# A change to a kernel

A Trainium2 kernel in raw Bass. Each change is traced through the code before it is run; then its result is given, and at the end why.

## The inputs

From the reference program:

~~~python
D_MODEL = 1024
BATCH = 1
SEQ = 512
DEPTH = 2
N_A = DEPTH // 2
N_B = DEPTH - N_A
CONV_WIDTH = 3
N_HEADS = 8
HEAD_DIM = 64
V_DIM = 2 * HEAD_DIM
D_FF = 4 * D_MODEL
Q_BLOCK = 128
EPS = 1e-6
NEG_INF = -1e30
kernel_name = "yoco_shortconv_diffattn_trunk"
_drawn_inputs = setup_inputs
def setup_inputs(seed: int = 0) -> dict:
    key = jax.random.key(seed)
    ks = jax.random.split(key, 24)
    f32 = jnp.float32
    def nrm(k, shape, scale):
        return jax.random.normal(k, shape, f32) * scale
    def gain(k, shape):
        return 1.0 + 0.02 * jax.random.normal(k, shape, f32)
    D = D_MODEL
    return {
        "x": jax.random.normal(ks[0], (BATCH, SEQ, D), f32),
        "a_norm": gain(ks[1], (N_A, D)),
        "a_w_in": nrm(ks[2], (N_A, D, 3 * D), D ** -0.5),
        "a_conv": nrm(ks[3], (N_A, CONV_WIDTH, D), CONV_WIDTH ** -0.5),
        "a_w_out": nrm(ks[4], (N_A, D, D), D ** -0.5),
        "kv_norm": gain(ks[5], (D,)),
        "w_kv": nrm(ks[6], (D, N_HEADS * 2 * HEAD_DIM + N_HEADS * V_DIM), D ** -0.5),
        "k_norm": gain(ks[7], (HEAD_DIM,)),
        "b_norm": gain(ks[8], (N_B, D)),
        "w_q": nrm(ks[9], (N_B, D, N_HEADS * 2 * HEAD_DIM), D ** -0.5),
        "q_norm": gain(ks[10], (N_B, HEAD_DIM)),
        "lam_q1": nrm(ks[11], (N_B, HEAD_DIM), 0.1),
        "lam_k1": nrm(ks[12], (N_B, HEAD_DIM), 0.1),
        "lam_q2": nrm(ks[13], (N_B, HEAD_DIM), 0.1),
        "lam_k2": nrm(ks[14], (N_B, HEAD_DIM), 0.1),
        "sub_norm": gain(ks[15], (N_B, V_DIM)),
        "w_o": nrm(ks[16], (N_B, N_HEADS * V_DIM, D), (N_HEADS * V_DIM) ** -0.5),
        "mlp_norm": gain(ks[17], (DEPTH, D)),
        "w_up": nrm(ks[18], (DEPTH, D, D_FF), D ** -0.5),
        "w_down": nrm(ks[19], (DEPTH, D_FF, D), D_FF ** -0.5),
    }
def setup_inputs(seed=0):
    import zlib
    import numpy as np
    out = dict(_drawn_inputs(seed))
    spreads = {}
    factors = {'kv_norm': 6.849,
     'k_norm': 8.0,
     'b_norm': 8.0,
     'q_norm': 8.0,
     'lam_k1': 3.357,
     'lam_q2': 3.85,
     'lam_k2': 5.641,
     'sub_norm': 8.0,
     'mlp_norm': 2.83}
    for name, (base, spread) in spreads.items():
        noise = np.random.default_rng([zlib.crc32(name.encode()), seed]).standard_normal(out[name].shape)
        drawn = base * np.exp(spread * noise) if base else spread * noise
        out[name] = __import__('jax').numpy.asarray(drawn.astype(out[name].dtype))
    for name, factor in factors.items():
        out[name] = (out[name] * factor).astype(out[name].dtype)
    return out
~~~

## The kernel

This version passes the check below. Parts that the changes do not touch are left out, as marked.

~~~python
import math
from contextlib import ExitStack
import concourse.bass as bass
from concourse import mybir
F32 = mybir.dt.float32
F32R = mybir.dt.float32r
BF16 = mybir.dt.bfloat16
ALU = mybir.AluOpType
ACT = mybir.ActivationFunctionType
AX_X = mybir.AxisListType.X
P = 128
T = 512
TB = T // P
D = 1024
KC = D // P
NQ = 4
H = 8
HD = 64
EPS = 1e-6
NEG = -1e30
LAM_INIT = 0.8 - 0.6 * math.exp(-0.3 * 1)
SLAB = 1024
N_PAR = 12
RAW = 2
RING = 4
AHEAD = 2
ACC = 4
BC, STAT = 6, 7
B_AT, B_O, B_T, B_Q = 4, 5, 6, 7
KV_BANKS = 6
Q_BANK = (4, 5, 0, 1, B_Q, B_Q, B_Q, B_Q)
QT_BANK = (B_T, B_O, B_T, B_O, B_T, B_T, B_T, B_T)
STEPS = 4 * H
WO_FILL = {(3, 1): (0,), (3, 2): (1,), (4, 1): (2,), (5, 1): (3,), (6, 1): (4,), (7, 1): (5,)}
WO_EARLY = {(2, 3): 0, (3, 3): 1, (4, 2): 2, (5, 2): 3}
K_T_AFTER = 7
X_BANK = (4, 5, 6, 7, 2, 3, 4, 5)
WO_BANK = (B_Q, 1, 2, 3, 0, 1, 2, 3)
WO_SPLITS = ((4, 5), (), (6,), (7,), (), (), (8,), (), (9,))
N_IN, N_OUT = 24, 8
S_IN = 0
S_OUT = S_IN + N_IN
S_MLP0 = S_OUT + N_OUT
S_KV = S_MLP0 + NQ * 16
S_Q = S_KV + 16
S_WO = S_Q + H
S_MLP1 = S_WO + 8
S_END = S_MLP1 + NQ * 16
U_IN, U_OUT, U_MLP0, U_KV, U_WO, U_MLP1 = 0, 24, 32, 96, 112, 120
I_A, I_Z, I_M0, I_KV, I_Q, I_O, I_M1 = range(7)
NORM_A, NORM_M0, NORM_B, NORM_M1 = range(4)
def slot(n):
    return n % RING
def freed(n):
    return n - RING + 1 if n >= RING else 0
def at_start(i):
    return isinstance(i, int) and i == 0
def build(nc, x, a_norm, a_w_in, a_conv, a_w_out, kv_norm, w_kv, k_norm, b_norm, w_q, q_norm,
          lam_q1, lam_k1, lam_q2, lam_k2, sub_norm, w_o, mlp_norm, w_up, w_down, out):
    with ExitStack() as ctx:
        def sb(name, shape, dt=F32):
            return ctx.enter_context(nc.sbuf_tensor(name, shape, dt))
        def sem(name):
            return ctx.enter_context(nc.semaphore(name))
        xT = sb("xT", [P, KC, T])
        h1 = sb("h1", [P, 2, KC, T], F32R)
        h2 = sb("h2", [P, 2, KC, T], F32R)
        ah = sb("ah", [P, 16, T], F32R)
        kv = sb("kv", [P, 16, T])
        w_raw = sb("w_raw", [P, RAW, SLAB])
        w_hi = sb("w_hi", [P, RING, SLAB], F32R)
        w_lo = sb("w_lo", [P, RING, SLAB], F32R)
        rB = sb("rB", [P, T])
        work = sb("work", [P, 4096])
        sqsum = work[:, 3584:4096]
        ident = sb("ident", [P, P])
        identb = sb("identb", [P, P], BF16)
# ... lines 78 to 102 left out
        ps = ctx.enter_context(nc.psum_tensor("ps", [P, 8, T], F32))
        g_a, g_m0, g_m1, g_kv, g_b = range(5)
        mix = [work[:, i * T:(i + 1) * T] for i in range(7)]
        U0 = 2 * T
        sqb = [work[:, 6 * T - 1024 + i * T:6 * T - 1024 + (i + 1) * T] for i in range(2)]
        p_buf = [kv[:, 2 * i:2 * i + 2, :] for i in range(2)]
        a_buf = [kv[:, 4 + i, :] for i in range(2)]
        a_T = [work[:, (6 + i) * T:(7 + i) * T] for i in range(2)]
        q_raw = [kv[:, c, :] for c in (6, 7, 4, 5, 6, 7, 6, 7)]
        q_sq = [work[:, i * T:(i + 1) * T] for i in range(2)]
        q_nrm = [work[:, (4 + i) * T:(5 + i) * T] for i in range(2)]
        v_all = kv[:, 8:16, :].rearrange("p a b -> p (a b)").rearrange("p (t f) -> p t f", t=TB)
        x_tok = kv[:, 0:8, :].rearrange("p a b -> p (a b)").rearrange("p (t f) -> p t f", t=TB)
        k_tok = [[kv[:, 4 * g:4 * g + 4, t * P:(t + 1) * P] for t in range(TB)] for g in range(2)]
        k_sq = [work[:, i * T:(i + 1) * T] for i in range(2)]
        o_sb, o_sq = work[:, 2 * T:3 * T], work[:, 3 * T:4 * T]
        h_of = [h1, h2, h1, h2, h1, h2, h1]
        s_x = [sem(f"s_x{c2}") for c2 in range(KC // 2)]
        s_w0 = sem("s_w0")
        s_w0hi = sem("s_w0hi")
        s_w0lo = sem("s_w0lo")
        s_gain_a = sem("s_gain_a")
        s_conv = sem("s_conv")
        s_par = sem("s_par")
        s_raw = [sem(f"s_raw{i}") for i in range(RAW)]
        s_whi = sem("s_whi")
        s_wlo = sem("s_wlo")
        s_used = sem("s_used")
        s_acc = sem("s_acc")
# ... lines 132 to 136 left out
        s_lo = sem("s_lo")
# ... lines 138 to 143 left out
        s_rB = sem("s_rB")
# ... lines 145 to 166 left out
        s_S = sem("s_S")
# ... lines 168 to 171 left out
        s_T = sem("s_T")
        s_ev = sem("s_ev")
        s_pv = sem("s_pv")
        s_oc = sem("s_oc")
        s_ost = sem("s_ost")
        s_oms = sem("s_oms")
        s_ors = sem("s_ors")
        s_on = sem("s_on")
        s_oT = sem("s_oT")
        s_fT = sem("s_fT")
        s_fc = sem("s_fc")
        s_out = sem("s_out")
        win_d = a_w_in.rearrange("l (k p) c -> p (l k) c", p=P)
        wout_d = a_w_out.rearrange("l (k p) c -> p (l k) c", p=P)
        wkv_d = w_kv.rearrange("(k p) c -> p k c", p=P)
        wq_d = w_q.rearrange("l (k p) c -> p (l k) c", p=P)
        wo_d = w_o.rearrange("l (k p) c -> p (l k) c", p=P)
        up_d = [w_up[l].rearrange("(k p) c -> p k c", p=P) for l in range(2)]
        dn_d = [w_down[l].rearrange("(k p) c -> p k c", p=P) for l in range(2)]
        out_d = out.rearrange("b (t p) d -> p (b t) d", p=P)
# ... lines 192 to 194 left out
        def _(sp):
            def load(n, src, off=0):
                if n >= RAW:
                    sp.wait_ge(s_wlo, off + n - RAW + 1)
                dst = w_raw[:, n % RAW, :].rearrange("p (k c) -> p k c", k=src.shape[1])
                sp.dma_start(dst, src).then_inc(s_raw[n % RAW], 16)
            def small(dst, src):
                sp.dma_start(dst, src).then_inc(s_par, 16)
            def cols(w, c):
                return w[:, :, c * P:(c + 1) * P]
            def load_x(c2):
                two = slice(c2 * 2 * P, (c2 + 1) * 2 * P)
                sp.dma_start(x_tok[:, :, two], x_d[:, :, two]).then_inc(s_x[c2], 16)
            load_x(0)
            sp.dma_start(w_raw[:, 0, 0:4 * P].rearrange("p (k c) -> p k c", k=4),
                         win_d[:, 0:4, KC * P:(KC + 1) * P]).then_inc(s_w0, 16)
            load_x(1)
            sp.dma_start(w_raw[:, 0, 4 * P:8 * P].rearrange("p (k c) -> p k c", k=4),
                         win_d[:, 4:8, KC * P:(KC + 1) * P]).then_inc(s_raw[0], 16)
            load_x(2)
            load_x(3)
            for j in range(KC):
                for i, part in enumerate((1, 2, 0)):
                    if j or i:
                        load(S_IN + 3 * j + i, cols(win_d, part * KC + j))
                    if j == 0 and i == 2:
                        with nc.allow_non_contiguous_dma(reason="conv taps: one float a feature"):
                            sp.dma_start(conv[:, :, :], a_conv.rearrange("l w (k p) -> p (l w) k", p=P)).then_inc(s_conv, 16)
                if j == 2:
                    with nc.allow_non_contiguous_dma(reason="gains: one float a feature"):
# ... lines 225 to 236 left out
            for m in range(KC):
                load(S_OUT + m, cols(wout_d, m))
            def mlp(layer, base):
                with sp.Fori(0, NQ) as q:
                    for j in range(8):
                        load(base + j, up_d[layer][:, :, bass.ds(q * D + j * P, P)], q * 16)
                    for m in range(8):
                        load(base + 8 + m, dn_d[layer][:, bass.ds(q * KC, KC), m * P:(m + 1) * P], q * 16)
            mlp(0, S_MLP0)
            for n in range(16):
                g, kk = n // 4, n % 4
                load(S_KV + n, wkv_d[:, 2 * kk:2 * kk + 2, g * T:(g + 1) * T])
            for n in range(8):
                g, kk = n // 4, n % 4
                load(S_Q + n, wq_d[:, 2 * kk:2 * kk + 2, g * T:(g + 1) * T])
            for m in range(KC):
                load(S_WO + m, cols(wo_d, m))
            mlp(1, S_MLP1)
            for m in range(KC):
                sp.wait_ge(s_fc, m + 1)
                sp.dma_start(out_d[:, :, m * P:(m + 1) * P],
                             kv[:, m, :].rearrange("p (t c) -> p t c", t=TB)).then_inc(s_out, 16)
            sp.wait_ge(s_out, 16 * KC)
        @block.gpsimd
        def _(pool):
            nc.gpsimd.memset(ident[:], 0.0).then_inc(s_zero, 1)
            nc.gpsimd.memset(maskb[:], 0.0).then_inc(s_zero, 1)
            pool.wait_ge(s_zero, 2)
            nc.gpsimd.affine_select(out=ident[:], in_=ident[:], compare_op=ALU.not_equal, fill=1.0, base=0,
                                    pattern=[[-1, P]], channel_multiplier=1).then_inc(s_zero, 1)
            nc.gpsimd.affine_select(out=maskb[:], in_=maskb[:], compare_op=ALU.is_ge, fill=NEG, base=0,
                                    pattern=[[-1, P]], channel_multiplier=1).then_inc(s_zero, 1)
            nc.gpsimd.memset(mhalf[:], -0.5).then_inc(s_zero, 1)
            def norm(i):
                if i > NORM_A:
                    pool.wait_ge(s_nst, i)
                    nc.gpsimd.memset(sqsum, 0.0).then_inc(s_zero, 1)
                    pool.wait_ge(s_zero, 5 + i)
                    for m in range(KC):
                        pool.wait_ge(s_sq, 8 * i + m + 1)
                        nc.gpsimd.tensor_tensor(sqsum, sqsum, sqb[m % 2], ALU.add).then_inc(s_add, 1)
                        pool.wait_ge(s_add, 8 * i + m + 1)
                pool.wait_ge(s_nms, i + 1)
                nc.gpsimd.tensor_tensor(rcol[:, i, :], nms[:, i, :], mhalf[:, 0:TB], ALU.pow).then_inc(s_nrc, 1)
            norm(NORM_A)
            norm(NORM_M0)
            norm(NORM_B)
            def q_power(u):
                pool.wait_ge(s_qms, u + 1)
                nc.gpsimd.tensor_tensor(qpw[:, u, :], qms[:, u, :], mhalf[:, 0:8], ALU.pow).then_inc(s_qrs, 1)
            def out_power(h):
                pool.wait_ge(s_oms, h + 1)
                if h:
                    pool.wait_ge(s_on, h)
                nc.gpsimd.tensor_tensor(ors[:], oms[:], mhalf[:, 0:TB], ALU.pow).then_inc(s_ors, 1)
            for g in range(2):
                pool.wait_ge(s_kms, g + 1)
                nc.gpsimd.tensor_tensor(k_rs[:, g, :], k_ms[:, g, :], mhalf[:], ALU.pow).then_inc(s_krs, 1)
            for u in range(5):
                q_power(u)
            for h in range(H):
                if h:
                    out_power(h - 1)
                if h < 3:
                    q_power(5 + h)
            out_power(H - 1)
            norm(NORM_M1)
        @block.tensor
        def _(pe):
            def wait_slab(n, off=0):
                pe.wait_ge(s_wlo, off + n + 1)
            def wait_acc(u, off=0):
                if u >= ACC:
                    pe.wait_ge(s_acc, off + u - ACC + 1)
            def product(bank, n, src, ks, wait_chunk=None):
                s = slot(n)
                for k in ks:
                    if wait_chunk is not None:
                        wait_chunk(k)
                    for i, (w, half) in enumerate(((w_hi, 0), (w_hi, 1), (w_lo, 0))):
                        last = nc.tensor.matmul(ps[:, bank, :], w[:, s, k * P:(k + 1) * P], src(half, k),
                                                start=(k == 0 and i == 0), stop=(k == KC - 1 and i == 2))
                return last
            def operand(i):
                return lambda half, k: h_of[i][:, half, k, :]
            def chunks_of(i):
                return lambda k: pe.wait_ge(s_lo, 8 * i + k + 1)
            def dense(n, u, i, first=False):
                wait_acc(u)
                wait_slab(n)
                product(u % ACC, n, operand(i), range(KC), chunks_of(i) if first else None).then_inc(s_used, 1)
            def norm_sums(i):
                pe.wait_ge(s_add, 8 * (i + 1))
                for t in range(TB):
                    last = nc.tensor.matmul(ps[:, STAT, 2 * t:2 * t + 2], sqsum[:, t * P:(t + 1) * P], ones2[:],
                                            start=True, stop=True)
                last.then_inc(s_nst, 1)
            def spread(bank, col, done):
                for t in range(TB):
                    last = nc.tensor.matmul(ps[:, bank, t * P:(t + 1) * P], col(t), ident[:], start=True, stop=True)
                last.then_inc(done, 1)
            def norm_spread(i):
                pe.wait_ge(s_nrc, i + 1)
                spread(BC, lambda t: rcol[:, i, t:t + 1].to_broadcast([P, P]), s_nbc)
            def transpose_x(c):
                pe.wait_ge(s_x[c // 2], 16)
                if c >= 6:
                    pe.wait_ge(s_xa, c - 5)
                    pe.wait_ge(s_lo, c - 5)
                for t in range(TB):
                    last = nc.tensor.transpose(ps[:, X_BANK[c], t * P:(t + 1) * P], x_tok[:, t, c * P:(c + 1) * P], ident[:])
                last.then_inc(s_xt, 1)
            def first_slab(k):
                if k == 0:
                    pe.wait_ge(s_w0lo, 1)
                if k == 4:
                    wait_slab(S_IN)
                return product(0, S_IN, operand(I_A), (k,), chunks_of(I_A))
# ... lines 355 to 370 left out
            for n in range(1, N_IN):
                if n in (2, 3):
                    pe.wait_ge(s_xa, n + 1)
                if n == 3:
                    wait_slab(S_IN + 3)
                    product(3, S_IN + 3, operand(I_A), range(0, 4))
                    norm_spread(NORM_A)
                    product(3, S_IN + 3, operand(I_A), range(4, KC)).then_inc(s_used, 1)
                else:
                    dense(S_IN + n, U_IN + n, I_A)
# ... lines 381 to 384 left out
            def mlp(layer, base, ubase, inp, norm):
                def quarter(q, first=False, last=False):
                    for j in range(8):
                        wait_acc(ubase + j, q * 16)
                        wait_slab(base + j, q * 16)
                        product((ubase + j) % ACC, base + j, operand(inp), range(KC),
                                chunks_of(inp) if first and j == 0 else None).then_inc(s_used, 1)
                        if first and j == 0:
                            norm_sums(norm)
                        if first and j == 1:
                            norm_spread(norm)
                    for m in range(8):
                        wait_acc(ubase + 8 + m, q * 16)
                        wait_slab(base + 8 + m, q * 16)
                        def act_chunk(k):
                            pe.wait_ge(s_alo, q * 8 + (32 * layer + k + 1))
                        product((ubase + m) % ACC, base + 8 + m, lambda half, k: ah[:, 8 * half + k, :],
                                range(KC), act_chunk if m == 0 else None).then_inc(s_used, 1)
                        if last and layer == 1 and m >= 1:
                            final(m - 1)
                    if last and layer == 1:
                        final(KC - 1)
                quarter(0, first=True)
                with pe.Fori(1, NQ - 1) as q:
                    quarter(q)
                quarter(NQ - 1, last=True)
            def final(m):
                pe.wait_ge(s_acc, U_MLP1 + 16 * (NQ - 1) + 8 + m + 1)
                if m >= 2:
                    pe.wait_ge(s_fc, m - 1)
                for t in range(TB):
                    last = nc.tensor.transpose(ps[:, BC + m % 2, t * P:(t + 1) * P], xT[:, m, t * P:(t + 1) * P], ident[:])
                last.then_inc(s_fT, 1)
            mlp(0, S_MLP0, U_MLP0, I_M0, NORM_M0)
            def transpose_k(h):
                pe.wait_ge(s_kn, TB * (h // 4 + 1))
                if h >= 2:
                    pe.wait_ge(s_kg, h - 1)
                for t in range(TB):
                    last = nc.tensor.transpose(ps[:, BC + h % 2, t * P:(t + 1) * P],
                                               kv[:, h, t * P:(t + 1) * P], ident[:])
                last.then_inc(s_kT, 1)
            for n in range(20):
# ... lines 428 to 431 left out
                for t in range(TB):
                    use = 4 * g + t
                    if kk == 0:
                        if use < ACC:
                            wait_acc(U_KV + use)
                        elif use >= KV_BANKS:
                            pe.wait_ge(s_acc, U_KV + use - KV_BANKS + 1)
                    for k2 in range(2):
                        k = 2 * kk + k2
                        if g == 0 and t == 0:
                            pe.wait_ge(s_lo, 8 * I_KV + k + 1)
                        if g == 4 and t == 0:
                            pe.wait_ge(s_lo, 8 * I_Q + k + 1)
                        for i, (half, w) in enumerate(((0, w_hi), (0, w_lo), (1, w_hi))):
                            last = nc.tensor.matmul(ps[:, use % KV_BANKS, :], tok[:, half, k, t * P:(t + 1) * P],
# ... lines 447 to 504 left out
            def weights_T(n):
                pe.wait_ge(s_at, n + 1)
                if n:
                    pe.wait_ge(s_ev, n)
                for j in range(n % 4 + 1):
                    last = nc.tensor.transpose(ps[:, B_AT, j * P:(j + 1) * P], a_buf[n % 2][:, j * P:(j + 1) * P], ident[:])
                last.then_inc(s_T, 1)
# ... lines 512 to 529 left out
            def project_out(m, ks):
                if 0 in ks:
                    wait_slab(S_WO + m)
                return product(WO_BANK[m], S_WO + m, operand(I_O), ks, chunks_of(I_O))
# ... lines 534 to 542 left out
            for n in range(STEPS):
# ... lines 544 to 552 left out
                if (h, i) == (H - 1, 2):
                    pe.wait_ge(s_exp, 2 * STEPS - 2)
                    project_out(1, range(0, 3))
                if (h, i) == (H - 1, 3):
# ... lines 557 to 563 left out
                weights_T(n)
            pe.wait_ge(s_exp, 2 * STEPS)
            project_out(1, range(5, 6))
            project_out(2, range(0, 2))
# ... lines 568 to 571 left out
                project_out(m, range(6, 7))
            out_T(H - 1)
            for m in range(ACC):
                project_out(m, range(7, 8)).then_inc(s_used, 1)
            for m in range(ACC, KC):
                if m > ACC:
                    wait_acc(U_WO + m)
                wait_slab(S_WO + m)
                product(WO_BANK[m], S_WO + m, operand(I_O), range(KC)).then_inc(s_used, 1)
            mlp(1, S_MLP1, U_MLP1, I_M1, NORM_M1)
        @block.scalar
        def _(act):
            with nc.allow_non_contiguous_dma(reason="gains: one float a feature"):
                act.dma_start(gains[:, g_a, :], a_norm.rearrange("l (k p) -> p (l k)", p=P)).then_inc(s_gain_a, 16)
            def split(n, off=0):
                act.wait_ge(s_raw[n % RAW], off * (16 // RAW) + 16 * (n // RAW + 1))
                if freed(n):
                    act.wait_ge(s_used, off + freed(n))
                nc.scalar.activation(w_hi[:, slot(n), :], w_raw[:, n % RAW, :], ACT.Copy).then_inc(s_whi, 1)
            def chunk_hi(i, m, g):
                nc.scalar.activation(h_of[i][:, 0, m, :], xT[:, m, :], ACT.Copy, scale=gains[:, g, m:m + 1]).then_inc(s_hi, 1)
            def square(i, m):
                if 8 * i + m >= 2:
                    act.wait_ge(s_add, 8 * i + m - 1)
                nc.scalar.activation(sqb[m % 2], xT[:, m, :], ACT.Square).then_inc(s_sq, 1)
            def row_scales(count):
                act.wait_ge(s_nbc, count)
                nc.scalar.activation(rB[:], ps[:, BC, :], ACT.Copy).then_inc(s_rB, 1)
            def x_hi(c):
                act.wait_ge(s_xt, c + 1)
                nc.scalar.activation(h1[:, 0, c, :], ps[:, X_BANK[c], :], ACT.Copy, scale=gains[:, g_a, c:c + 1]).then_inc(s_hi, 1)
            def x_copy(c):
                act.wait_ge(s_lo, c + 1)
                nc.scalar.activation(xT[:, c, :], ps[:, X_BANK[c], :], ACT.Copy).then_inc(s_xa, 1)
            act.wait_ge(s_cst, 1)
            nc.scalar.activation(rsum[:, 0, 0, :], ones2[:], ACT.Copy)
            act.wait_ge(s_gain_a, 16)
            x_hi(0)
            act.wait_ge(s_w0, 16)
            nc.scalar.activation(w_hi[:, 0, 0:4 * P], w_raw[:, 0, 0:4 * P], ACT.Copy).then_inc(s_w0hi, 1)
            x_hi(1)
            act.wait_ge(s_raw[0], 16)
# ... lines 614 to 650 left out
            def mlp(layer, base, ubase, count, after):
                def quarter(q, first=False, last=False):
                    for j in range(8):
                        split(base + j + AHEAD, q * 16)
                        if first and j == 1:
                            row_scales(count)
                        for jj in ((0, 1) if j == 1 else () if j == 0 else (j,)):
                            act.wait_ge(s_r, q * 8 + (32 * layer + jj + 1))
                            nc.scalar.activation(ah[:, jj, :], mix[jj % 2], ACT.Square).then_inc(s_ahi, 1)
                    for m in range(8):
                        n = base + 8 + m + AHEAD
                        if not (last and n + q * 16 >= S_END):
                            split(n, q * 16)
                        if last:
                            after(m)
                quarter(0, first=True)
                with act.Fori(1, NQ - 1) as q:
                    quarter(q)
                quarter(NQ - 1, last=True)
            def after0(m):
                act.wait_ge(s_acc, U_MLP0 + 56 + m + 1)
                chunk_hi(I_KV, m, g_kv)
                square(NORM_B, m)
# ... lines 674 to 706 left out
            def q_hi(u):
                act.wait_ge(s_qT, u + 1)
                g, t = divmod(u, 4)
                nc.scalar.activation(h2[:, 0, 4 * g:4 * g + 4, t * P:(t + 1) * P],
                                     ps[:, QT_BANK[u], :].rearrange("p (h q) -> p h q", h=4), ACT.Copy,
                                     scale=hgs[:, 0:1]).then_inc(s_qhi, 1)
# ... lines 713 to 724 left out
            def evacuate(n):
                act.wait_ge(s_T, n + 1)
                if n >= 2:
                    act.wait_ge(s_pv, n - 1)
                kw = (n % 4 + 1) * P
                nc.scalar.activation(a_T[n % 2][:, 0:kw], ps[:, B_AT, 0:kw], ACT.Copy).then_inc(s_ev, 1)
            def copy_o(h):
                act.wait_ge(s_pv, 4 * h + 4)
                if h:
                    act.wait_ge(s_oT, h)
                    act.wait_ge(s_oms, h)
                nc.scalar.activation(o_sb, ps[:, B_O, :], ACT.Copy).then_inc(s_oc, 1)
                nc.scalar.activation(o_sq, ps[:, B_O, :], ACT.Square).then_inc(s_oc, 1)
            def out_hi(h):
                act.wait_ge(s_oT, h + 1)
                nc.scalar.activation(h2[:, 0, h, :], ps[:, B_T, :], ACT.Copy, scale=hgs[:, 2:3]).then_inc(s_hi, 1)
# ... lines 741 to 769 left out
            out_hi(H - 1)
            for m in range(KC):
                for n in WO_SPLITS[m]:
                    split(S_WO + n)
                act.wait_ge(s_acc, U_WO + m + 1)
                chunk_hi(I_M1, m, g_m1)
                square(NORM_M1, m)
            for n in WO_SPLITS[KC]:
                split(S_WO + n)
            def after1(m):
                if m >= 1:
                    copy_out(m - 1)
            def copy_out(m):
                act.wait_ge(s_fT, m + 1)
                nc.scalar.activation(kv[:, m, :], ps[:, BC + m % 2, :], ACT.Copy).then_inc(s_fc, 1)
            mlp(1, S_MLP1, U_MLP1, 3, after1)
            copy_out(KC - 1)
        @block.vector
        def _(dve):
            V = nc.vector
            mixed = [0]
            def mix_step(ins):
                mixed[0] += 1
                ins.then_inc(s_mix, 1)
                dve.wait_ge(s_mix, mixed[0])
            def split(n, off=0):
                dve.wait_ge(s_whi, off + n + 1)
                V.tensor_tensor(w_lo[:, slot(n), :], w_raw[:, n % RAW, :], w_hi[:, slot(n), :].bitcast(F32),
                                ALU.subtract).then_inc(s_wlo, 1)
            def chunk_lo(i, m, g):
                dve.wait_ge(s_hi, 8 * i + m + 1)
                V.scalar_tensor_tensor(h_of[i][:, 1, m, :], xT[:, m, :], gains[:, g, m:m + 1],
                                       h_of[i][:, 0, m, :].bitcast(F32), ALU.mult, ALU.subtract).then_inc(s_lo, 1)
            def residual(n, bank, m, off=0):
                dve.wait_ge(s_used, off + n + 1)
                V.tensor_tensor(xT[:, m, :], ps[:, bank, :], xT[:, m, :], ALU.add).then_inc(s_acc, 1)
            def mean_squares(i):
                dve.wait_ge(s_nst, i + 1)
                V.tensor_scalar(nms[:, i, :], ps[:, STAT, 0:2 * TB].rearrange("p (t c) -> p t c", c=2)[:, :, 0], 1.0 / D, EPS,
                                ALU.mult, ALU.add).then_inc(s_nms, 1)
            V.memset(ones2[:], 1.0).then_inc(s_cst, 1)
            V.memset(mix[2][:, 0:2], 0.0).then_inc(s_mix, 1)
            mixed[0] += 1
            dve.wait_ge(s_zero, 3)
            V.tensor_copy(identb[:], ident[:]).then_inc(s_cst, 1)
            def x_lo(c):
                dve.wait_ge(s_hi, c + 1)
                V.scalar_tensor_tensor(h1[:, 1, c, :], ps[:, X_BANK[c], :], gains[:, g_a, c:c + 1],
                                       h1[:, 0, c, :].bitcast(F32), ALU.mult, ALU.subtract).then_inc(s_lo, 1)
# ... lines 819 to 880 left out
            def mlp(layer, base, ubase, norm, scales, after):
                def unit(j, q):
                    c = 32 * layer + j + 1
                    dve.wait_ge(s_used, q * 16 + base + j + 1)
                    if not (at_start(q) and layer == 0 and j < 2):
                        dve.wait_ge(s_ahi, q * 8 + c - 2)
                    V.scalar_tensor_tensor(mix[j % 2], ps[:, (ubase + j) % ACC, :], 0.0, rB[:], ALU.max, ALU.mult).then_inc(s_r, 1)
                    dve.wait_ge(s_r, q * 8 + c)
                    V.tensor_tensor(mix[2], mix[j % 2], mix[j % 2], ALU.mult).then_inc(s_acc, 1)
                    dve.wait_ge(s_acc, q * 16 + ubase + j + 1)
                    dve.wait_ge(s_ahi, q * 8 + c)
                    V.tensor_tensor(ah[:, 8 + j, :], mix[2], ah[:, j, :].bitcast(F32), ALU.subtract).then_inc(s_alo, 1)
                def quarter(q, first=False, last=False):
                    for j in range(8):
                        split(base + j + AHEAD, q * 16)
                        if first and j == 0:
                            mean_squares(norm)
                        if first and j == 1:
                            dve.wait_ge(s_rB, scales)
                        for jj in ((0, 1) if j == 1 else () if j == 0 else (j,)):
                            unit(jj, q)
                    for m in range(8):
                        n = base + 8 + m
                        if not (last and n + AHEAD + q * 16 >= S_END):
                            split(n + AHEAD, q * 16)
                        residual(n, (ubase + 8 + m) % ACC, m, q * 16)
                        if last:
                            after(m)
                quarter(0, first=True)
                with dve.Fori(1, NQ - 1) as q:
                    quarter(q)
                quarter(NQ - 1, last=True)
            def after0(m):
                dve.wait_ge(s_acc, U_MLP0 + 56 + m + 1)
                chunk_lo(I_KV, m, g_kv)
# ... lines 916 to 968 left out
            def q_stats(u):
                t = u % 4
                dve.wait_ge(s_qsq, 2 * u + 2)
                V.tensor_reduce(qsum[:, u % 2, :], q_sq[u % 2].rearrange("p (c d) -> p c d", d=HD), AX_X,
                                ALU.add).then_inc(s_qst, 1)
                dve.wait_ge(s_qst, u + 1)
                V.tensor_scalar(qms[:, u, :], qsum[:, u % 2, :], r2[:, t:t + 1], EPS, ALU.mult, ALU.add).then_inc(s_qms, 1)
# ... lines 976 to 984 left out
            def q_lo(u):
                g, t = divmod(u, 4)
                dve.wait_ge(s_qhi, u + 1)
                V.scalar_tensor_tensor(h2[:, 1, 4 * g:4 * g + 4, t * P:(t + 1) * P],
                                       ps[:, QT_BANK[u], :].rearrange("p (h q) -> p h q", h=4), hgs[:, 0:1],
                                       h2[:, 0, 4 * g:4 * g + 4, t * P:(t + 1) * P].bitcast(F32),
                                       ALU.mult, ALU.subtract).then_inc(s_qlo, 1)
            def row_max(m):
                b = m % 2
                kw = (m % 4 + 1) * P
                dve.wait_ge(s_S, m + 1)
                if m >= 2:
                    dve.wait_ge(s_exp, 2 * m - 2)
                V.tensor_reduce(nmax[:, b, :], ps[:, 2 * b:2 * b + 2, 0:kw], AX_X, ALU.max, negate=True).then_inc(s_mx, 1)
# ... lines 999 to 1021 left out
            def out_norm(h):
                dve.wait_ge(s_ors, h + 1)
                o_rows = o_sb.rearrange("p (t e) -> p t e", t=TB)
                V.tensor_tensor(o_rows, o_rows, ors[:].unsqueeze(2).to_broadcast([P, TB, P]), ALU.mult).then_inc(s_on, 1)
            def out_lo(h):
                dve.wait_ge(s_hi, 8 * I_O + h + 1)
                V.scalar_tensor_tensor(h2[:, 1, h, :], ps[:, B_T, :], hgs[:, 2:3], h2[:, 0, h, :].bitcast(F32),
                                       ALU.mult, ALU.subtract).then_inc(s_lo, 1)
# ... lines 1030 to 1072 left out
            out_lo(H - 1)
            for m in range(KC):
                for n in WO_SPLITS[m]:
                    split(S_WO + n)
                residual(S_WO + m, WO_BANK[m], m)
                dve.wait_ge(s_acc, U_WO + m + 1)
                chunk_lo(I_M1, m, g_m1)
            for n in WO_SPLITS[KC]:
                split(S_WO + n)
            mlp(1, S_MLP1, U_MLP1, NORM_M1, 3, lambda m: None)
_INS = ["x", "a_norm", "a_w_in", "a_conv", "a_w_out", "kv_norm", "w_kv", "k_norm", "b_norm", "w_q", "q_norm",
        "lam_q1", "lam_k1", "lam_q2", "lam_k2", "sub_norm", "w_o", "mlp_norm", "w_up", "w_down"]
def kernel(**inputs):
    import numpy as np
    import concourse.bacc as bacc
    from concourse.bass_utils import run_bass_kernel_spmd
    nc = bacc.Bacc("TRN2", target_bir_lowering=False, num_devices=1)
    arrays, args = {}, []
    for name in _INS:
        a = np.ascontiguousarray(inputs[name])
        arrays[f"in_{name}"] = a
        args.append(nc.dram_tensor(f"in_{name}", a.shape, mybir.dt.from_np(a.dtype), kind="ExternalInput").ap())
    out = nc.dram_tensor("out_x", (1, T, D), F32, kind="ExternalOutput").ap()
    build(nc, *args, out)
    r = run_bass_kernel_spmd(nc, [arrays], core_ids=[0])
    return r.results[0]["out_x"]
~~~

## The check

Each version is built for the chip and then run in the instruction-level simulator with its race detector on. The run must end, and the outputs must be finite and agree with the reference within bounds. A version can fail by a data race, a semaphore race, a deadlock, NaN or inf, wrong values, a read of memory that it has not written, or a refusal by the build. The simulator fills memory that was never written with NaN and refuses most reads of bytes that still belong to an earlier tile.

## Change 1, to the kernel above

~~~diff
--- before.py
+++ after.py
@@ -53,6 +53,14 @@
     return n % RING
 def freed(n):
     return n - RING + 1 if n >= RING else 0
+PRODUCTS = 7
+PER_Q = 8 + 2 * PRODUCTS
+RA, RB, RC = (4, 5), (6, 7), (2, 3)
+CHAIN = (RA, RC, RB, RA, RB, RA, RA)
+FRESH = (True, True, True, False, False, False, False)
+C_PART = ((0, 0), (0, 0), (1, 1), (0, 1), (0, 1), (1, 1), (1, 0))
+def entry(q, e):
+    return S_MLP1 + PER_Q * q + e
 def at_start(i):
     return isinstance(i, int) and i == 0
 def build(nc, x, a_norm, a_w_in, a_conv, a_w_out, kv_norm, w_kv, k_norm, b_norm, w_q, q_norm,
@@ -65,7 +73,9 @@
         xT = sb("xT", [P, KC, T])
         h1 = sb("h1", [P, 2, KC, T], F32R)
         h2 = sb("h2", [P, 2, KC, T], F32R)
-        ah = sb("ah", [P, 16, T], F32R)
+        with nc.sbuf_tensor("ah", [P, 16, T], F32R) as ah:
+            pass
+        b_raw = sb("b_raw", [P, 8, SLAB])
         kv = sb("kv", [P, 16, T])
         w_raw = sb("w_raw", [P, RAW, SLAB])
         w_hi = sb("w_hi", [P, RING, SLAB], F32R)
@@ -111,10 +121,19 @@
         q_raw = [kv[:, c, :] for c in (6, 7, 4, 5, 6, 7, 6, 7)]
         q_sq = [work[:, i * T:(i + 1) * T] for i in range(2)]
         q_nrm = [work[:, (4 + i) * T:(5 + i) * T] for i in range(2)]
+        t_raw = kv[:, 8:16, :].rearrange("p (s a) c -> p s (a c)", a=2)
+        q11, q21, q12, q22 = [b_raw[:, 2 * i:2 * i + 2, :] for i in range(4)]
+        t1, t2 = t_raw[:, 0:2, :], t_raw[:, 2:4, :]
+        b_src = [q11, q21, t1, t2, q22, q12, q11]
+        a_11, a_12, a_21, a_22 = [xT[:, 4 * k:4 * k + 4, t * 256:(t + 1) * 256] for t, k in ((0, 0), (0, 1), (1, 0), (1, 1))]
+        s_1, s_2, s_3 = [work[:, (2 + 2 * i) * T:(4 + 2 * i) * T].rearrange("p (k t) -> p k t", t=256) for i in range(3)]
+        a_src = [a_11, a_12, s_1, s_2, s_1, s_3, a_22]
+        a_op = [[h2[:, half, 2 * b:2 * b + 2, :].rearrange("p a (k t) -> p (a k) t", t=256) for half in range(2)] for b in range(4)]
         v_all = kv[:, 8:16, :].rearrange("p a b -> p (a b)").rearrange("p (t f) -> p t f", t=TB)
         x_tok = kv[:, 0:8, :].rearrange("p a b -> p (a b)").rearrange("p (t f) -> p t f", t=TB)
         k_tok = [[kv[:, 4 * g:4 * g + 4, t * P:(t + 1) * P] for t in range(TB)] for g in range(2)]
         k_sq = [work[:, i * T:(i + 1) * T] for i in range(2)]
+        r_up = mix[0:2]
         o_sb, o_sq = work[:, 2 * T:3 * T], work[:, 3 * T:4 * T]
         h_of = [h1, h2, h1, h2, h1, h2, h1]
         s_x = [sem(f"s_x{c2}") for c2 in range(KC // 2)]
@@ -178,6 +197,15 @@
         s_ors = sem("s_ors")
         s_on = sem("s_on")
         s_oT = sem("s_oT")
+        s_b = [sem(f"s_b{i}") for i in range(4)]
+        s_up = sem("s_up")
+        s_asq = sem("s_asq")
+        s_tsum = sem("s_tsum")
+        s_ssum = sem("s_ssum")
+        s_xhi = sem("s_xhi")
+        s_xlo = sem("s_xlo")
+        s_dp = sem("s_dp")
+        s_dv = sem("s_dv")
         s_fT = sem("s_fT")
         s_fc = sem("s_fc")
         s_out = sem("s_out")
@@ -251,11 +279,36 @@
                 load(S_Q + n, wq_d[:, 2 * kk:2 * kk + 2, g * T:(g + 1) * T])
             for m in range(KC):
                 load(S_WO + m, cols(wo_d, m))
-            mlp(1, S_MLP1)
-            for m in range(KC):
-                sp.wait_ge(s_fc, m + 1)
-                sp.dma_start(out_d[:, :, m * P:(m + 1) * P],
-                             kv[:, m, :].rearrange("p (t c) -> p t c", t=TB)).then_inc(s_out, 16)
+            def load_up(q, j):
+                n = S_MLP1 + 8 * q + j
+                if j >= 2:
+                    sp.wait_ge(s_wlo, entry(q, j - 1))
+                else:
+                    sp.wait_ge(s_wlo, entry(q - 1, 7 + j) if q else n - 1)
+                sp.dma_start(w_raw[:, n % RAW, :].rearrange("p (k c) -> p k c", k=KC),
+                             up_d[1][:, :, q * D + j * P:q * D + (j + 1) * P]).then_inc(s_raw[n % RAW], 16)
+            def load_down(q, part):
+                if q:
+                    sp.wait_ge(s_wlo, entry(q - 1, (22, 12, 20, 18)[part]))
+                k0, n0 = q * KC + 4 * (part % 2), T * (part // 2)
+                for i in range(2):
+                    sp.dma_start(b_raw[:, 2 * part + i, :].rearrange("p (k c) -> p k c", k=2),
+                                 dn_d[1][:, k0 + 2 * i:k0 + 2 * i + 2, n0:n0 + T]).then_inc(s_b[part], 16)
+            for q in range(NQ):
+                load_up(q, 0)
+                load_up(q, 1)
+                if q == 0:
+                    sp.wait_ge(s_S, STEPS)
+                for part in (1, 3, 2, 0):
+                    load_down(q, part)
+                for j in range(2, 8):
+                    load_up(q, j)
+            for p, done in ((1, 0), (4, 1), (5, 2), (6, 3)):
+                half, nh = C_PART[p]
+                for tb in range(2):
+                    t = 2 * half + tb
+                    sp.wait_ge(s_dv, 14 * (NQ - 1) + 2 * p + tb + 1)
+                    sp.dma_start(out_d[:, t, nh * T:(nh + 1) * T], x_tok[:, t, nh * T:(nh + 1) * T]).then_inc(s_out, 16)
             sp.wait_ge(s_out, 16 * KC)
         @block.gpsimd
         def _(pool):
@@ -400,21 +453,71 @@
                             pe.wait_ge(s_alo, q * 8 + (32 * layer + k + 1))
                         product((ubase + m) % ACC, base + 8 + m, lambda half, k: ah[:, 8 * half + k, :],
                                 range(KC), act_chunk if m == 0 else None).then_inc(s_used, 1)
-                        if last and layer == 1 and m >= 1:
-                            final(m - 1)
-                    if last and layer == 1:
-                        final(KC - 1)
                 quarter(0, first=True)
                 with pe.Fori(1, NQ - 1) as q:
                     quarter(q)
                 quarter(NQ - 1, last=True)
-            def final(m):
-                pe.wait_ge(s_acc, U_MLP1 + 16 * (NQ - 1) + 8 + m + 1)
+            def tokens_T(m):
                 if m >= 2:
                     pe.wait_ge(s_fc, m - 1)
                 for t in range(TB):
-                    last = nc.tensor.transpose(ps[:, BC + m % 2, t * P:(t + 1) * P], xT[:, m, t * P:(t + 1) * P], ident[:])
+                    last = nc.tensor.transpose(ps[:, RA[m % 2], t * P:(t + 1) * P], xT[:, m, t * P:(t + 1) * P], ident[:])
                 last.then_inc(s_fT, 1)
+            def up_unit(q, j):
+                v = 8 * q + j
+                if v < 4:
+                    wait_acc(U_MLP1 + v)
+                else:
+                    pe.wait_ge(s_up, v - 3)
+                if q and j in (2, 3):
+                    pe.wait_ge(s_dv, 14 * (q - 1) + j + 1)
+                pe.wait_ge(s_wlo, entry(q, j + 1))
+                s_ = entry(q, j) % RING
+                for k in range(KC):
+                    if v == 0:
+                        pe.wait_ge(s_lo, 8 * I_M1 + k + 1)
+                    for i, (w, half) in enumerate(((w_hi, 0), (w_hi, 1), (w_lo, 0))):
+                        last = nc.tensor.matmul(ps[:, v % 4, :], w[:, s_, k * P:(k + 1) * P], h1[:, half, k, :],
+                                                start=(k == 0 and i == 0), stop=(k == KC - 1 and i == 2))
+                last.then_inc(s_used, 1)
+            def down_product(q, p):
+                pe.wait_ge(s_wlo, entry(q, 10 + 2 * p))
+                pe.wait_ge(s_xlo, PRODUCTS * q + p + 1)
+                op = a_op[(PRODUCTS * q + p) % 4]
+                done = 14 * q + 1
+                for tb in range(2):
+                    if p == 0 and q:
+                        pe.wait_ge(s_dv, done + tb - 2)
+                    elif p == 0:
+                        pe.wait_ge(s_fc, KC)
+                    elif p == 1:
+                        pe.wait_ge(s_up, 8 * q + 8)
+                    elif p == 2 and q:
+                        pe.wait_ge(s_dv, done + tb - 6)
+                    elif p == 2:
+                        pe.wait_ge(s_rB, 3)
+                    else:
+                        pe.wait_ge(s_dv, done + tb + (0, 4, 6, 10)[p - 3])
+                    for k in range(4):
+                        s_ = entry(q, 8 + 2 * p + k // 2) % RING
+                        cols = slice((k % 2) * T, (k % 2 + 1) * T)
+                        for i, (half, w) in enumerate(((0, w_hi), (0, w_lo), (1, w_hi))):
+                            last = nc.tensor.matmul(ps[:, CHAIN[p][tb], :], op[half][:, k, tb * P:(tb + 1) * P], w[:, s_, cols],
+                                                    start=(FRESH[p] and k == 0 and i == 0), stop=(k == 3 and i == 2),
+                                                    skip_group_check=not FRESH[p])
+                    last.then_inc(s_dp, 1)
+            def mlp1():
+                for q in range(NQ):
+                    for j in range(8):
+                        up_unit(q, j)
+                        if q == 0:
+                            if j == 0:
+                                norm_sums(NORM_M1)
+                            if j == 1:
+                                norm_spread(NORM_M1)
+                            tokens_T(j)
+                    for p in range(PRODUCTS):
+                        down_product(q, p)
             mlp(0, S_MLP0, U_MLP0, I_M0, NORM_M0)
             def transpose_k(h):
                 pe.wait_ge(s_kn, TB * (h // 4 + 1))
@@ -578,7 +681,7 @@
                     wait_acc(U_WO + m)
                 wait_slab(S_WO + m)
                 product(WO_BANK[m], S_WO + m, operand(I_O), range(KC)).then_inc(s_used, 1)
-            mlp(1, S_MLP1, U_MLP1, I_M1, NORM_M1)
+            mlp1()
         @block.scalar
         def _(act):
             with nc.allow_non_contiguous_dma(reason="gains: one float a feature"):
@@ -776,14 +879,79 @@
                 square(NORM_M1, m)
             for n in WO_SPLITS[KC]:
                 split(S_WO + n)
-            def after1(m):
-                if m >= 1:
-                    copy_out(m - 1)
-            def copy_out(m):
+            def raw_up(q, j):
+                n = S_MLP1 + 8 * q + j
+                act.wait_ge(s_raw[n % RAW], 16 * (n // RAW + 1))
+                return w_raw[:, n % RAW, :]
+            def raw_down(q, e):
+                p, i = divmod(e - 8, 2)
+                if p in (0, 1, 4):
+                    act.wait_ge(s_b[(0, 1, 0, 0, 3)[p]], 32 * (q + 1))
+                else:
+                    act.wait_ge(s_tsum, 8 * q + (0, 0, 0, 2, 0, 4, 6)[p] + i + 1)
+                return b_src[p][:, i, :]
+            def ring_free(q, e):
+                e -= RING
+                if e < 0:
+                    q, e = q - 1, e + PER_Q
+                if q < 0:
+                    act.wait_ge(s_used, S_MLP1 + e - PER_Q + 1)
+                elif e < 8:
+                    act.wait_ge(s_used, S_MLP1 + 8 * q + e + 1)
+                else:
+                    act.wait_ge(s_dp, 14 * q + 2 * ((e - 8) // 2) + 2)
+            def hi(q, e):
+                src = raw_up(q, e) if e < 8 else raw_down(q, e)
+                ring_free(q, e)
+                nc.scalar.activation(w_hi[:, entry(q, e) % RING, :], src, ACT.Copy).then_inc(s_whi, 1)
+            def copy_x(m):
                 act.wait_ge(s_fT, m + 1)
-                nc.scalar.activation(kv[:, m, :], ps[:, BC + m % 2, :], ACT.Copy).then_inc(s_fc, 1)
-            mlp(1, S_MLP1, U_MLP1, 3, after1)
-            copy_out(KC - 1)
+                nc.scalar.activation(x_tok[:, :, m * P:(m + 1) * P], ps[:, RA[m % 2], :].rearrange("p (t c) -> p t c", t=TB),
+                                     ACT.Copy).then_inc(s_fc, 1)
+            def squared(q, j):
+                act.wait_ge(s_up, 8 * q + j + 1)
+                if q:
+                    act.wait_ge(s_xlo, PRODUCTS * q)
+                nc.scalar.activation(xT[:, j, :], r_up[j % 2], ACT.Square).then_inc(s_asq, 1)
+            def a_hi(q, p, ks=slice(0, 4)):
+                if PRODUCTS * q + p >= 4:
+                    act.wait_ge(s_dp, 2 * (PRODUCTS * q + p - 3))
+                if p in (2, 3, 4, 5):
+                    act.wait_ge(s_ssum, 5 * q + (3, 4, 5, 1)[p - 2])
+                else:
+                    act.wait_ge(s_asq, 8 * q + (4 if p == 0 else 8 if p == 6 else 4 + ks.stop))
+                nc.scalar.activation(a_op[(PRODUCTS * q + p) % 4][0][:, ks, :], a_src[p][:, ks, :], ACT.Copy).then_inc(s_xhi, 1)
+            for q in range(NQ):
+                for j in range(8):
+                    if j + 2 < 8:
+                        hi(q, j + 2)
+                    if q == 0 and j == 1:
+                        row_scales(3)
+                    if q == 0 and j:
+                        copy_x(j - 1)
+                    if j:
+                        squared(q, j - 1)
+                    if q == 0 and j == 7:
+                        copy_x(7)
+                    if j == 5:
+                        a_hi(q, 0)
+                    if j >= 5:
+                        hi(q, j + 3)
+                    if j == 7:
+                        a_hi(q, 1, slice(0, 2))
+                squared(q, 7)
+                hi(q, 11)
+                a_hi(q, 1, slice(2, 4))
+                a_hi(q, 2)
+                for p in range(1, PRODUCTS):
+                    if p < PRODUCTS - 1:
+                        hi(q, 10 + 2 * p)
+                        hi(q, 11 + 2 * p)
+                    elif q < NQ - 1:
+                        hi(q + 1, 0)
+                        hi(q + 1, 1)
+                    if p + 2 < PRODUCTS:
+                        a_hi(q, p + 2)
         @block.vector
         def _(dve):
             V = nc.vector
@@ -1079,7 +1247,114 @@
                 chunk_lo(I_M1, m, g_m1)
             for n in WO_SPLITS[KC]:
                 split(S_WO + n)
-            mlp(1, S_MLP1, U_MLP1, NORM_M1, 3, lambda m: None)
+            def lo(q, e):
+                src = w_raw[:, (S_MLP1 + 8 * q + e) % RAW, :] if e < 8 else b_src[(e - 8) // 2][:, e % 2, :]
+                slot_ = entry(q, e) % RING
+                dve.wait_ge(s_whi, entry(q, e + 1))
+                V.tensor_tensor(w_lo[:, slot_, :], src, w_hi[:, slot_, :].bitcast(F32), ALU.subtract).then_inc(s_wlo, 1)
+            def rectified(q, j):
+                v = 8 * q + j
+                dve.wait_ge(s_used, S_MLP1 + v + 1)
+                if v >= 2:
+                    dve.wait_ge(s_asq, v - 1)
+                V.scalar_tensor_tensor(r_up[j % 2], ps[:, v % 4, :], 0.0, rB[:], ALU.max, ALU.mult).then_inc(s_up, 1)
+            def t_sum(q, i, half):
+                n = 8 * q + 2 * i + half
+                if i == 0:
+                    dve.wait_ge(s_b[0], 32 * (q + 1))
+                    dve.wait_ge(s_b[2], 32 * (q + 1))
+                elif i == 1:
+                    dve.wait_ge(s_b[3], 32 * (q + 1))
+                    dve.wait_ge(s_tsum, 8 * q + half + 1)
+                elif i == 3:
+                    dve.wait_ge(s_b[1], 32 * (q + 1))
+                    dve.wait_ge(s_tsum, 8 * q + 2 + half + 1)
+                out_, x_, y_ = ((t1, q12, q11), (t2, q22, t1), (q12, q22, q12), (q11, q21, t2))[i]
+                V.tensor_tensor(out_[:, half, :], x_[:, half, :], y_[:, half, :], ALU.subtract).then_inc(s_tsum, 1)
+            def s_sum(q, which):
+                if which == 3:
+                    dve.wait_ge(s_asq, 8 * q + 4)
+                    V.tensor_tensor(s_3, a_11, a_21, ALU.subtract).then_inc(s_ssum, 1)
+                elif which in ("1a", "1b"):
+                    ks = slice(0, 2) if which == "1a" else slice(2, 4)
+                    dve.wait_ge(s_asq, 8 * q + 4 + ks.stop)
+                    V.tensor_tensor(s_1[:, ks, :], a_21[:, ks, :], a_22[:, ks, :], ALU.add).then_inc(s_ssum, 1)
+                elif which == 2:
+                    dve.wait_ge(s_ssum, 5 * q + 3)
+                    V.tensor_tensor(s_2, s_1, a_11, ALU.subtract).then_inc(s_ssum, 1)
+                else:
+                    dve.wait_ge(s_ssum, 5 * q + 4)
+                    V.tensor_tensor(s_1, a_12, s_2, ALU.subtract).then_inc(s_ssum, 1)
+            a_split = [0]
+            def a_lo(q, p, ks=slice(0, 4)):
+                op = a_op[(PRODUCTS * q + p) % 4]
+                a_split[0] += 1
+                dve.wait_ge(s_xhi, a_split[0])
+                ins = V.tensor_tensor(op[1][:, ks, :], a_src[p][:, ks, :], op[0][:, ks, :].bitcast(F32), ALU.subtract)
+                if ks.stop == 4:
+                    ins.then_inc(s_xlo, 1)
+            def add_product(q, p, tb):
+                half, nh = C_PART[p]
+                part = x_tok[:, 2 * half + tb, nh * T:(nh + 1) * T]
+                dve.wait_ge(s_dp, 14 * q + 2 * p + tb + 1)
+                if q == 0 and p == 0:
+                    dve.wait_ge(s_fc, KC)
+                earlier = 14 * q + 2 * (1, 0, 5, 4, 3, 2, 6)[p] - (14 if p in (0, 2, 3, 6) else 0) + tb + 1
+                if earlier > 0:
+                    dve.wait_ge(s_dv, earlier)
+                V.tensor_tensor(part, ps[:, CHAIN[p][tb], :], part, ALU.add).then_inc(s_dv, 1)
+            for q in range(NQ):
+                for j in range(8):
+                    if j + 2 < 8:
+                        lo(q, j + 2)
+                    if q == 0 and j == 0:
+                        mean_squares(NORM_M1)
+                    if q == 0 and j == 1:
+                        dve.wait_ge(s_rB, 3)
+                    if j:
+                        rectified(q, j - 1)
+                    if j == 0 and q:
+                        for tb in range(2):
+                            add_product(q - 1, PRODUCTS - 1, tb)
+                    if j < 3:
+                        t_sum(q, j, 0)
+                        t_sum(q, j, 1)
+                    if j == 5:
+                        a_lo(q, 0)
+                    if j >= 5:
+                        lo(q, j + 3)
+                    if j == 6:
+                        s_sum(q, 3)
+                        t_sum(q, 3, 0)
+                    if j == 7:
+                        t_sum(q, 3, 1)
+                        a_lo(q, 1, slice(0, 2))
+                        s_sum(q, "1a")
+                rectified(q, 7)
+                lo(q, 11)
+                a_lo(q, 1, slice(2, 4))
+                s_sum(q, "1b")
+                a_lo(q, 2)
+                s_sum(q, 2)
+                for p in range(1, PRODUCTS):
+                    if p < PRODUCTS - 1:
+                        for tb in range(2):
+                            add_product(q, p - 1, tb)
+                        lo(q, 10 + 2 * p)
+                        lo(q, 11 + 2 * p)
+                        if p == 2:
+                            s_sum(q, 4)
+                        if p + 2 < PRODUCTS:
+                            a_lo(q, p + 2)
+                        if p == PRODUCTS - 2:
+                            add_product(q, p, 0)
+                    else:
+                        add_product(q, p - 1, 1)
+                        if q < NQ - 1:
+                            lo(q + 1, 0)
+                            lo(q + 1, 1)
+            for tb in range(2):
+                add_product(NQ - 1, PRODUCTS - 1, tb)
 _INS = ["x", "a_norm", "a_w_in", "a_conv", "a_w_out", "kv_norm", "w_kv", "k_norm", "b_norm", "w_q", "q_norm",
         "lam_q1", "lam_k1", "lam_q2", "lam_k2", "sub_norm", "w_o", "mlp_norm", "w_up", "w_down"]
 def kernel(**inputs):
~~~

### Trace

1. Hunks in order.
 - Helpers: `PRODUCTS`, `CHAIN`, `FRESH`, `C_PART`, and `entry(q, e)` = 128 + 22q + e.
 - `ah` is closed at once and `b_raw` takes its place.
 - New views: `t_raw` on kv 8–15, `s_1..s_3` on `work`, `a_op` on h2, `r_up` on mix 0–1.
 - Thirteen semaphore names appear.
 - SP: `load_up`, `load_down`, and output DMAs from `x_tok`.
 - PE: `tokens_T`, `up_unit`, `down_product`.
 - ACT: `hi`, `copy_x`, `squared`, `a_hi`.
 - DVE: `lo`, `rectified`, `t_sum`, `s_sum`, `a_lo`, `add_product`.

2. Algebra. Left factors are A11, A12, S1=A21+A22, S2=S1−A11, S4=A12−S2, S3=A11−A21, A22. Right factors are B11, B21, T1=B12−B11, T2=B22−T1, B22, B22−B12, B21−T2.
 - RA holds P0, then P0+P3, then +P5, then +P6. RB holds P2, then +P4. RC holds P1.
 - C11 gets P0 and P1. C12 gets (P0+P3)+(P2+P4). C22 gets P2 + (P0+P3+P5). C21 gets P0+P3+P5+P6.
 - This is the Winograd form with the sign of T4 folded into the last factor. The values agree, and the few extra sums cost little beside the hi/lo split.

3. Shapes. `load_down` part 0 is k 0–3, n 0–511 (q11); part 1 is q21, part 2 q12, part 3 q22. A b slab holds two k of 512 columns, and `entry(q, 8 + 2 * p + k // 2)` with `(k % 2) * T` addresses the same layout. `a_op` is [P,4,256]; its tb slices are 128 tokens wide. Outputs are 512 fp32, one bank. The operands are F32R written by ACT and DVE, and each DVE add takes one PSUM input. All are legal for their engines.

4. Does `b_raw` destroy `ah` while it is live? Both are 32768 bytes a partition (16·512·4 and 8·1024·4), so the total does not grow if the freed place is reused. mlp(0) still names `ah`. The first DMA into `b_raw` follows `sp.wait_ge(s_S, STEPS)`, with 32 the last score step, and PE finishes mlp(0)'s matmuls before it. The omitted scores and weights lines may use `ah` too; nothing printed shows a use after the last score.

5. w_raw. `load_up(0,0)` waits s_wlo ≥ 127 and `load_up(0,1)` waits 128, the old n−RAW+1. For (1,0), n=136, slab 134 is entry(0,6), and the wait is `entry(0,7)`: closed. For (3,5) the wait is entry(3,4), i.e. lo(3,3) done. `lo` runs in entry order: 2–7 at j=0–5, 8–10 at j=5–7, 11, then pairs 12 to 21, then the next 0 and 1. `hi` matches, so s_whi and s_wlo count correctly. Entries 0 and 1 of q=0 are split by `WO_SPLITS` values 8 and 9.

6. Weight ring. hi(0,2) reuses slab 126's slot and waits s_used ≥ 128−2+1=127. hi(q,12) replaces entry 8 and waits s_dp ≥ 14q+2, both token blocks of product 0. hi(q+1,0) replaces entry 18 and waits 14q+12. All match.

7. b_raw reloads. q21 is last read by lo(11) and by `t_sum(q,3,1)`, issued before lo(11); the wait is entry 12. q22 ends at 17 (wait 18), q12 at 19 (20), q11 at 21 (22). In-place `q11 = q21 - t2`: half 0 is written at j=6 after lo(8) and lo(9), half 1 after lo(9). Each `lo` waited for its `hi`, so the `hi` readers are finished. Each part's two DMAs are awaited as the full 32(q+1), which heeds the Trainium skill's DMA page: only the full increment means the data has landed.

8. Could t1, t2 overwrite `v_all` while PE reads it? DVE's last `residual` waits for the w_o products, issued after the values matmuls. The Trainium skill's TensorE page says matmuls complete in program order. For q≥1, t1's last readers were entries 12 and 13, already split. Closed.

9. Activations. `s_3` covers `sqsum` and `s_2` covers `sqb`. By j=6 DVE has waited on s_nst in `mean_squares`, and PE had waited for all s_add before that. `s_1` is rewritten by S4 at p=2 after a_lo(q,2), which waited for a_hi(q,2). s_ssum rises 3,1a,1b,2,4 to 5q+5; the waits 3,4,5,1 fit. `squared(1,0)` overwrites xT after s_xlo ≥ 7, so a_22's reads are over.

10. Could `squared(0, j)` overwrite xT before its transpose? At j=1 ACT issues copy_x(0), which waits s_fT ≥ 1, and then squared(0,0); xT's chunk readers are ordered by s_lo before PE's first unit. The last unit, `squared(0,7)`, follows copy_x(7). Closed. a_op reuse: product 7q+p waits 2(7q+p−3), the end of four products earlier.

11. PSUM. up v=0..3 waits s_acc 117..120, the residuals of WO_BANK 0,1,2,3. In q≥1 banks 2,3 wait s_dv 14(q−1)+3 and +4, the product-1 adds. Product 0 waits s_fc 8 or 14q−1+tb (the last product's adds). Product 2 waits s_rB 3 or 14q−5+tb. Products 3–6 wait for the adds of products 0, 2, 3, 5. Does another start clear the accumulation bits between chained products? Up units use banks 0–3, and RA, RB are 4–7; the norm's bank 6 and 7 matmuls and `tokens_T` precede. The bits stay set, so the chain adds as the skill's PSUM page describes.

12. Cycles. q=0: tokens_T(2) needs copy_x(0), after row_scales, which needs norm_spread after up_unit(0,1), issued earlier. Middle: add_product(q,5,0) at DVE p=5 needs PE product 5, hence lo(19) and a_lo(q,5), both earlier, and the dv count of product 3's add, made at p=4. Product 6 needs lo(21) and dv 14q+11, 14q+12, both before DVE's next quarter. hi(q+1,2) waits for product 6; DVE's lo(q+1,2) waits on that, after its add of (5,1). SP reaches load_up(q,2) after lo(q−1,21). No ring of waits is found.

13. Accumulators and output. Product 2's `earlier` is 14q−14+10+tb+1, product 5 of the quarter before; product 4's points to product 3. Output waits at q=3 name products 1, 4, 5, 6, the last adder of each part. Eight DMAs give 128 = 16·KC.

14. No fault survives. The riskiest new access is the `b_raw` DMA over `ah`, closed by `sp.wait_ge(s_S, STEPS)`; omitted users of `ah` and the builder's handling of the released tensor leave some doubt. The forecast is a pass.

Verdict before the run: it passes the check (chance of passing: 84 in 100).

### Result

The version passed the check. It also gave the right result on a Trainium2 chip.

## Why change 1 passed

A near version failed with a data race:

~~~text
RaceCondition: Single-core race (core 0)
READ(kv) without proper synchronization with prior op WRITE(kv) which is DVE instruction #689, but this READ is only synchronized with DVE instructions through #688.
Prior Instruction I-9181 : DVE TensorTensor wait:S[s_fc]>=8 out=[dt.float32@kv_set:[[8192, 128], [1, 512]]] in=[dt.float32@ps_set+2048:[[4096, 128], [1, 512]], dt.float32@kv_set:[[8192, 128], [1, 512]]] op=AluOpType.add  update:S[s_dv]++1
Current Instruction I-9192 : DVE TensorTensor wait:S[s_dp]>=3 out=[dt.float32@kv_set:[[8192, 128], [1, 512]]] in=[dt.float32@ps_set+1024:[[4096, 128], [1, 512]], dt.float32@kv_set:[[8192, 128], [1, 512]]] op=AluOpType.add  update:S[s_dv]++1
~~~

From that version to this one:

~~~diff
--- before.py
+++ after.py
@@ -1300,4 +1300,7 @@
                 if q == 0 and p == 0:
                     dve.wait_ge(s_fc, KC)
+                earlier = 14 * q + 2 * (1, 0, 5, 4, 3, 2, 6)[p] - (14 if p in (0, 2, 3, 6) else 0) + tb + 1
+                if earlier > 0:
+                    dve.wait_ge(s_dv, earlier)
                 V.tensor_tensor(part, ps[:, CHAIN[p][tb], :], part, ALU.add).then_inc(s_dv, 1)
             for q in range(NQ):
~~~

Strassen-like chaining makes seven products add into four output quarters, so each `x_tok` block is read and rewritten by several VectorE adds. `C_PART` gives products 0 and 1 the same part, (0, 0).

In the near version, the write waits `s_fc` ≥ 8 and reads PSUM at 2048, bank 4: product 0, tb 0. The racing read waits `s_dp` ≥ 3 and reads PSUM at 1024, bank 2: product 1, tb 0. Both use `x_tok[:, 0, 0:512]` in kv. `s_dp` shows the matmul finished and says nothing about the earlier VectorE write. Likely #688 is `s_sum(q, 2)`, reached through `s_ssum`, `a_hi` and `s_xhi`.

The passing version computes `earlier` = 1 for that read and waits on `s_dv`. VectorE issues the adds so that product p, block tb is increment 14q + 2p + tb + 1. The index list names the last adder of each part, the previous quarter's for products 0, 2, 3 and 6. In quarter 0 those four need no wait.

The message decides: program order on VectorE does not order a read after a write. The skill's VectorE page agrees, but says one intervening operation removes the measured staleness. Several stand between this pair, so harm on a chip is unlikely; the near version on a chip: not run.

The trace in hindsight. The forecast was right. Step 13 comes nearest: it works out `earlier` for products 2 and 4, though it never asks why adds on one engine need that wait, and skips product 1, the pair that raced in the near version. Step 14 names the `b_raw` DMA as riskiest instead.

Step 1 is false: "Thirteen semaphore names". The diff creates 12 semaphores, four in `s_b` and eight single ones, under 9 names.

Steps 4 and 8 rested partly on the left-out scores, weights and values lines. The pass settles step 14's doubt, that the builder accepts the released `ah` space and that no left-out line uses `ah` in conflict, for this version.

To carry over. When partial results are added in place by several instructions of one VectorE queue, check that each add comes behind an explicit drain or a wait on a completion count covering the last add to the same block, including the one from the previous loop trip; here, for product 1, a wait on the matmul alone did not order it.
